# A change to a kernel

A Trainium2 kernel in raw Bass. Each change is traced through the code before it is run; then its result is given, and at the end why.

## The inputs

From the reference program:

~~~python
D_MODEL = 1024
BATCH = 1
SEQ = 128
DEPTH = 2
DEC_BATCH = 1
DEC_SEQ = 128
PAST_LEN = 128
GRID_W = 64
N_EVEN = (DEPTH + 1) // 2
N_ODD = DEPTH // 2
N_MOD = 6
NORM_EPS = 1e-6
HY_W = D_MODEL // 2
HY_ORDER = 2
HY_SHORT = 3
HY_EMB = 33
HY_BANDS = (HY_EMB - 1) // 2
HY_FFN = 64
HY_TARGET = 1e-2
HY_FAST = 0.3
HY_SLOW = 1.5
RW_W = D_MODEL // 2
RW_N = 64
RW_H = RW_W // RW_N
RW_WLORA = 32
RW_ALORA = 32
RW_GLORA = 96
RW_LN_EPS = 64e-5
RW_PROJ = 3 * RW_W + 2 * RW_WLORA + 2 * RW_ALORA + RW_GLORA
P_EVEN = 3 * HY_W + RW_PROJ
GD_H = 8
GD_DK = 128
GD_DV = 128
GD_QK = GD_H * GD_DK
GD_W = GD_H * GD_DV
GD_CONV = 3
GD_CHUNK = 64
P_ODD = 2 * GD_QK + 2 * GD_W + 4 * GD_H
D_FF = 2816
N_EXP = 8
TOP_K = 2
E_FF = 3584
kernel_name = 'hybrid_hyena_rwkv7_gdn_diffusion_step'
~~~

The reference program's inputs, by name, type and shape:

~~~text
x_prompt: float32 [1, 128, 1024]
x_sample: float32 [1, 128, 1024]
state_rwkv: float32 [1, 1, 2, 8, 64, 64]
state_gdn: float32 [1, 1, 2, 8, 128, 128]
c: float32 [1, 1024]
c_ctx: float32 [1024]
ada_w: float32 [2, 1024, 6144]
ada_b: float32 [2, 6144]
norm_mix_g: float32 [2, 1024]
norm_ffn_g: float32 [2, 1024]
final_norm_g: float32 [1024]
e_w_in: float32 [1, 1024, 3296]
e_hy_conv_w: float32 [1, 3, 1536]
e_hy_conv_b: float32 [1, 1536]
e_hf_w1: float32 [1, 33, 64]
e_hf_b1: float32 [1, 64]
e_hf_freq1: float32 [1, 64]
e_hf_w2: float32 [1, 64, 64]
e_hf_b2: float32 [1, 64]
e_hf_freq2: float32 [1, 64]
e_hf_w3: float32 [1, 64, 2048]
e_hy_bias: float32 [1, 2, 512]
e_rw_mu: float32 [1, 1760]
e_rw_w0: float32 [1, 2, 512]
e_rw_w2: float32 [1, 2, 32, 512]
e_rw_a0: float32 [1, 2, 512]
e_rw_a2: float32 [1, 2, 32, 512]
e_rw_g2: float32 [1, 96, 512]
e_rw_kk: float32 [1, 512]
e_rw_ka: float32 [1, 512]
e_rw_rk: float32 [1, 8, 64]
e_rw_ln_w: float32 [1, 512]
e_rw_ln_b: float32 [1, 512]
e_w_out: float32 [1, 1024, 1024]
e_ffn_w_in: float32 [1, 1024, 5632]
e_ffn_w_out: float32 [1, 2816, 1024]
o_w_in: float32 [1, 1024, 4128]
o_conv_w: float32 [1, 3, 3072]
o_A_log: float32 [1, 2, 8]
o_dt_bias: float32 [1, 2, 8]
o_norm_g: float32 [1, 128]
o_w_out: float32 [1, 1024, 1024]
o_router: float32 [1, 1024, 8]
o_moe_w_in: float32 [1, 8, 1024, 7168]
o_moe_w_out: float32 [1, 8, 3584, 1024]
~~~

## The kernel

This version passes the check below. Parts that the changes do not touch are left out, as marked.

~~~python
import math
from contextlib import ExitStack
import numpy as np
import concourse.bass as bass
from concourse import mybir
F32 = mybir.dt.float32
U8 = mybir.dt.uint8
I32 = mybir.dt.int32
ALU = mybir.AluOpType
ACT = mybir.ActivationFunctionType
AX = mybir.AxisListType
P = 128
T = 128
NS = 2
TT = NS * T
D = 1024
DC = D // P
HYC = 4
RWC = 4
RWN = 64
KAPPA = math.exp(-0.5)
# ... lines 22 to 28 left out
HB64 = P // 2
# ... lines 30 to 37 left out
FIRST = {}
_n = 0
for _name, _k in STREAM:
    FIRST[_name] = _n
# ... lines 42 to 72 left out
    row, col = i[:, None], i[None, :]
# ... lines 74 to 124 left out
    rr, cc = (tok // 64).astype(np.float32), (tok % 64).astype(np.float32)
# ... lines 126 to 129 left out
def program(nc, A, O):
    ctx = ExitStack()
    with ctx:
# ... lines 133 to 146 left out
            def last(self, eng, ins):
                self.n += 1
                ins.then_inc(self.sem, 1)
            def sync(self, eng):
                eng.wait_ge(self.sem, self.n)
        ps = [ctx.enter_context(nc.psum_tensor(f"bank{i}", [P, 512], F32)) for i in range(8)]
# ... lines 153 to 161 left out
        ARENA = (nc.SBUF_PARTITION_SIZE_BYTES - 16384 - 768 - 4 * (RING * TILE + DC * TT + NPARAM + NCONST[0] + 192 + 64 + TT + 256)
                 - NMASK) // 4 // 8 * 8
        arena = sb("arena", [P, ARENA])
        floats = [0]
# ... lines 166 to 176 left out
        def drop(to):
            floats[0] = to
        def pcol(name, i=0, n=None):
            o, k = PCOL[name]
            n = k - i if n is None else n
            return par[:, o + i:o + i + n]
        cons = {0: con0}
        def cc(name):
            g, o, k = CCOL[name]
            return cons[g][:, o:o + k]
        ident, ones, bones = cc("ident"), cc("ones"), cc("bones")
# ... lines 188 to 194 left out
        dve_link, act_link, pool_link = Link("dve_link"), Link("act_link"), Link("pool_link")
# ... lines 196 to 203 left out
        def feed(sp, upto):
            while feed.n < STREAM_TILES and BEFORE[feed.n] < upto:
                n = feed.n
                if BEFORE[n] >= 0:
                    sp.wait_ge(s_used, BEFORE[n] + 1)
                sp.dma_start(slot(n), A["stream"][n]).then_inc(s_slot[SLOT[n]], 16)
                feed.n += 1
        feed.n = 0
# ... lines 212 to 273 left out
        rwp = take(14, TT)
        yT = take(DC, TT)
        m_rw = floats[0]
        hT = take(DC, TT)
        HA = take(2, 512)
        HB = take(2, 512)
        cons[1] = take(NCONST[1])
        m_hy = floats[0]
# ... lines 282 to 295 left out
        s_silc, s_ada, s_adat, s_mod = sem("silu_c_ready"), sem("ada_copied"), sem("ada_transposed"), sem("mod_ready")
# ... lines 297 to 306 left out
        def pe_ada(pe, G):
            if G:
                pe.wait_ge(s_mod, G)
            for t in range(2):
                n = ADA_TILES[2 * G + t]
                arrived(pe, n)
                for j in range(DC):
                    for f in range(4):
                        mm = nc.tensor.matmul(ps[7][32 * f:32 * f + 32, t * P:(t + 1) * P], silc[:, j, :],
                                              tile_in(n)[:, j, f * P:(f + 1) * P], start=(j == 0), stop=(j == DC - 1),
                                              tile_position=(0, 32 * f))
                mm.then_inc(s_used, 1)
        def act_ada(act, G, buf):
            used(act, ADA_TILES[2 * G + 1])
            nc.scalar.activation(buf, ps[7][:, 0:TT], ACT.Copy).then_inc(s_ada, 1)
        def pe_ada_t(pe, G, buf):
            pe.wait_ge(s_ada, G + 1)
            for t in range(2):
                mm = nc.tensor.transpose(ps[7][:, t * P:(t + 1) * P], buf[:, t * P:(t + 1) * P], ident)
            mm.then_inc(s_adat, 1)
        def dve_ada(dve, G):
            dve.wait_ge(s_adat, G + 1)
            layer, m = G // 6, 8 * (G % 6)
            nc.vector.tensor_tensor(mod[:, layer, m:m + 8, :],
                                    ps[7][:, 0:TT].rearrange("p (m r) -> p m r", r=32)[:, :, 0:NS],
                                    pcol(f"ada_b{layer}")[:, m:m + 8].unsqueeze(2).broadcast_to([P, 8, 2]), ALU.add)\
                .then_inc(s_mod, 1)
        def used(eng, n):
            eng.wait_ge(s_used, n + 1)
        def dve_scl(dve, sub):
            layer, second = divmod(sub, 2)
            dve.wait_ge(s_mod, 6 * layer + 3 * second + 2)
            g = pcol(["gmix", "gffn"][second] + str(layer)).unsqueeze(2).broadcast_to([P, DC, 2])
            m = 24 * second + 8
            dve_link(dve, nc.vector.tensor_scalar(scl[:, sub], mod[:, layer, m:m + 8, :], 1.0, None, ALU.add))
            dve_link(dve, nc.vector.tensor_tensor(scl[:, sub], scl[:, sub], g, ALU.mult))
        with nc.Block() as block:
            @block.sync
            def _(sp):
                for dst, src in ((par[:], A["par"]), (con0[:], A["con0"]), (feats[:], A["feats"]), (hfw[:], A["hfw"])):
                    sp.dma_start(dst, src).then_inc(s_const, 16)
                for dst, src in ((xT[:], A["xT"]), (pos[:], A["pos"])):
                    sp.dma_start(dst, src).then_inc(s_par, 16)
                for dst, src in ((win[:].rearrange("p a c -> p (a c)"), A["window"]),
                                 (hbias[:].rearrange("p a c -> p (a c)"), A["hbias"].partition_broadcast(P)),
                                 (cons[1], A["con1"])):
                    sp.dma_start(dst, src).then_inc(s_win, 16)
                feed(sp, 0)
            @block.gpsimd
            def _(pool):
                nc.gpsimd.memset(silc[:], 0.0).then_inc(s_silc, 1)
# ... lines 358 to 396 left out
                    nc.tensor.matmul(ps[2 + o][:], cc("dft_c"), fsum[:, 0, o, :], start=True, stop=True).then_inc(s_ft, 1)
                    nc.tensor.matmul(ps[4 + o][:], cc("dft_s"), fsum[:, 1, o, :], start=True, stop=True).then_inc(s_ft, 1)
# ... lines 399 to 452 left out
        lora = arena[:, ARENA - 1024:ARENA - 512]
        s0 = arena[:, ARENA - 512:].rearrange("p (g c v) -> p g c v", g=2, c=4)
        assert floats[0] <= ARENA - 1024
        s_rwc = sem("rwkv_params_loaded")
        EC = 26
        def projected(eng, m, last, first, before=0):
# ... lines 459 to 464 left out
            def _(sp):
                sp.dma_start(mask_f, A["masks"]).then_inc(s_par, 16)
                for dst, src in ((lora, A["lora"]), (s0, A["s0rw"])):
                    sp.dma_start(dst, src).then_inc(s_rwc, 16)
                feed(sp, FIRST["even_in"] + EVEN_IN_TILES - 4)
            @block.gpsimd
            def _(pool):
                nc.gpsimd.memset(pad[:], 0.0).then_inc(s_pz, 1)
                pool.wait_ge(s_par, 48)
                nc.gpsimd.tensor_copy(masks[:], mask_f)
            @block.scalar
            def _(act):
                act.wait_ge(s_pz, 1)
                for m in range(EC):
                    projected(act, m, EC - 1, FIRST["even_in"])
                    if m >= 4:
                        act.wait_ge(s_pc, m - 3)
                    rows = 96 if m == EC - 1 else P
                    src = ps[m % 4][0:rows, 0:TT].rearrange("p (s t) -> p s t", s=NS)
                    nc.scalar.activation(pad[0:rows, m % 4, :, 1:T + 1], src, ACT.Copy).then_inc(s_pad, 1)
# ... lines 485 to 527 left out
        drop(m_u)
        vt = hT.rearrange("p j t -> p (j t)").rearrange("p (g s c) -> p g s c", g=2, s=NS)
        za = take(4, 512)
        sp_ab = take(2, 512)
        adac2 = take(TT)
# ... lines 533 to 609 stand in the diff
        NTX, NXU = (LEVELS - 2, LEVELS - 1), (LEVELS - 1, LEVELS - 2)
        blk = lambda h: slice(HB64 * h, HB64 * h + HB64)
        s_Z, s_Zs = ([sem(f"{n}{g}") for g in range(2)] for n in ("solved", "solution_copied"))
        class Inversion:
# ... lines 614 to 660 left out
            def dve_level(self, dve, r, l):
                for g in range(2):
# ... lines 663 to 667 left out
                    if l < LEVELS - 1 or g == 0:
                        dve.wait_ge(s_XU[g], r * NXU[g] + l)
                        dve.wait_ge(s_U[g], r * NU[g] + l)
                        nc.vector.copy_predicated(self.U[g], self.level_mask(1, l),
                                                  ps[2 + g][:, 0:4 * HB64].rearrange("p (q t) -> p q t", q=4)).then_inc(s_U[g], 1)
# ... lines 673 to 696 left out
            def solution_part(self, eng, r, g, k):
                rows = blk(g if k == 0 else 1 - g)
                dst = (self.H if k == 1 else self.Z)[g][rows].rearrange("p q v -> p (q v)")
                eng.wait_ge(s_Z[g], 3 * r + k + 1)
                return dst, ps[2 + g if k == 1 else g][rows, 0:4 * self.n]
            def act_solve(self, act, r):
                for k in range(3):
                    dst, src = self.solution_part(act, r, 0, k)
                    nc.scalar.activation(dst, src, ACT.Copy).then_inc(s_Zs[0], 1)
            def dve_solve(self, dve, r):
                for k in range(3):
                    dst, src = self.solution_part(dve, r, 1, k)
                    nc.vector.tensor_copy(dst, src).then_inc(s_Zs[1], 1)
# ... lines 710 to 720 stand in the diff
            n = math.prod(shape)
            ap = spare[:, spared[0]:spared[0] + n]
            spared[0] += n
# ... lines 724 to 740 stand in the diff
        g2 = AT[1].rearrange("p q k t -> p (q k t)")[0:96, 0:512]
        ybuf, std = take_spare(TT), take_spare(TT)
        RHS_LEVEL = 3
        s_zero = sem("scores_zeroed")
        s_kr, s_ksq, s_kss, s_krt = sem("kk_raw_ready"), sem("kk_squared"), sem("kk_sumsq_done"), sem("kk_root_done")
        s_tanh = sem("lora_tanh_done")
        s_lor, s_sg, s_Q, s_exp, s_unit = (sem("lora_done"), sem("sigmoids_done"), sem("decay_sums_ready"),
# ... lines 748 to 750 left out
        s_Y, s_Ys, s_S, s_Ss = sem("rw_out_done"), sem("rw_out_copied"), sem("rw_state_done"), sem("rw_state_copied")
        s_s0, s_bon, s_bss, s_bons = sem("s0_scaled"), sem("bonus_arg_ready"), sem("bonus_sum_done"), sem("bonus_ready")
# ... lines 753 to 765 left out
        def pe_out_proj(pe, first, src, sig, begun):
            for d in range(DC):
# ... lines 768 to 771 left out
                elif d % 2:
                    mm.then_inc(sig, 1)
        s_uk, s_kd = sem("unit_key_ready"), sem("keys_scaled")
        v3 = lambda ap: ap.rearrange("p (s t) -> p s t", s=NS)
# ... lines 776 to 781 stand in the diff
                feed(sp, FIRST["ada1"] + 12)
                sp.wait_ge(s_Y, RWC)
                sp.dma_start(g2, A["g2"]).then_inc(s_rwc, 16)
                sp.wait_ge(s_Ss, 8)
                sp.dma_start(O["srw"], sst).then_inc(s_stored, 16)
# ... lines 787 to 815 stand in the diff
                            pool.wait_ge(s_Z[g], 3 * c)
# ... lines 817 to 863 stand in the diff
                    if c:
                        act.wait_ge(s_S, 2 * c)
                    nc.scalar.activation(vtok.rearrange("p s t -> p (s t)"), ps[7][:, 256:512], ACT.Copy).then_inc(s_tks, 1)
                    for g in range(2):
                        act.wait_ge(s_tk, 3 * c + 2 + g)
                        nc.scalar.activation(bkt[g].rearrange("p a t -> p (a t)"), ps[6][:, TT:2 * TT], ACT.Copy).then_inc(s_tks, 1)
# ... lines 870 to 883 stand in the diff
                                nc.scalar.activation(Gs[g].rearrange("p q v -> p (q v)"), ps[7][:, g * TT:(g + 1) * TT], ACT.Copy)\
                                    .then_inc(s_Gs, 1)
# ... lines 886 to 892 stand in the diff
                square(RWC - 1)
                deviation(RWC - 1)
            @block.tensor
# ... lines 896 to 905 stand in the diff
                    nc.tensor.matmul(ps[6][:, 0:TT], bones, yT[:, 4 + c, :], start=True, stop=True).then_inc(s_mn, 1)
# ... lines 907 to 922 stand in the diff
                        pe.wait_ge(s_Ys, c)
                        pe.wait_ge(s_bons, c)
                    else:
                        pe.wait_ge(s_sg, 4)
# ... lines 927 to 929 left out
                    for g in range(2):
# ... lines 931 to 933 left out
                        pe.wait_ge(s_unit, k + 1)
                        pe.wait_ge(s_sg, 4 * (c + 1))
                        if k:
                            pe.wait_ge(s_sel, 6 * k)
                        if c and g == 0:
                            inv.solved(pe, c)
                            pe.wait_ge(s_Ss, 2 * c)
                        for s in range(NS):
                            tok = slice(s * T, (s + 1) * T)
                            for i in range(2):
                                for hh in range(2):
                                    nc.tensor.matmul(ps[2 * s + hh][:, i * TT:(i + 1) * TT].rearrange("p (a t) -> p a t", a=2),
                                                     bk[g][blk(hh), i, tok], ar[c % 2][g][blk(hh), :, tok], start=True, stop=True,
                                                     tile_position=(HB64 * hh, 0))
                        for s in range(NS):
                            for h in range(2):
                                part = slice(s * T + HB64 * h, s * T + HB64 * h + HB64)
                                for hh in range(2):
                                    mm = nc.tensor.matmul(ps[4 + hh][blk(h), s * HB64:(s + 1) * HB64], ar[c % 2][g][blk(hh), 0, part],
                                                          bk[g][blk(hh), 0, part], start=True, stop=True,
                                                          tile_position=(HB64 * hh, HB64 * h))
                        mm.then_inc(s_gen, 1)
                        pe.wait_ge(s_tks, 3 * c + 1 + g)
                        for i in range(2):
                            mm = nc.tensor.transpose(ps[6][:, TT + i * T:TT + (i + 1) * T], bk[g][:, i, 0:T], ident)
                        mm.then_inc(s_tk, 1)
                        for G in ada_groups(c, g):
# ... lines 961 to 967 stand in the diff
                    for l in range(1, LEVELS):
# ... lines 969 to 975 stand in the diff
                            mean(c - 1)
                        if l == 4 and c:
# ... lines 978 to 991 left out
                    inv.pe_solve(pe, c, Gs, lambda g: pe.wait_ge(s_Gs, 2 * c + g + 1), [AT[g][:, :, 0, :] for g in range(2)])
# ... lines 993 to 1004 left out
                    mm.then_inc(s_Y, 1)
# ... lines 1006 to 1010 left out
                    pe.wait_ge(s_bon, c + 1)
                    pe.wait_ge(s_Ys, c + 1)
                    nc.tensor.matmul(ps[6][:, TT:2 * TT], bones, bon[c % 2], start=True, stop=True).then_inc(s_bss, 1)
                pe_out_begin(pe, FIRST["even_out"], yT, 4, range(2))
                mean(RWC - 1)
                pe.wait_ge(s_tanh, 2)
                pe.wait_ge(s_rwc, 48)
                for c in range(RWC):
                    mm = nc.tensor.matmul(ps[4 + c // 2][:, (c % 2) * TT:(c % 2 + 1) * TT], g2[:, c * P:(c + 1) * P],
                                          rwp[0:96, 13, :], start=True, stop=True)
                mm.then_inc(s_gg, 1)
                variance(RWC - 1)
                pe.wait_ge(s_Ss, 2 * RWC)
                pe_out_begin(pe, FIRST["even_out"], yT, 4, range(2, DC))
# ... lines 1025 to 1038 stand in the diff
                    V.scalar_tensor_tensor(y, ps[6][:, 0:TT], -1 / 64.0, y, ALU.mult, ALU.add).then_inc(s_yc, 1)
                def norm(c):
                    y = yT[:, 4 + c, :]
                    dve.wait_ge(s_std, c + 1)
                    dve_link(dve, V.reciprocal(std, std))
# ... lines 1044 to 1059 stand in the diff
                    dve.wait_ge(s_exp, 4 * (k + 1))
                    dve.wait_ge(s_kd, k + 1)
# ... lines 1062 to 1067 left out
                    dve_link.last(dve, V.tensor_tensor(bk[g][:, 0, :], sgs[g], avs[g], ALU.mult))
                    V.tensor_tensor(bk[g][:, 1, :], sgs[g], kd[g], ALU.mult).then_inc(s_unit, 1)
                    if c >= 2:
                        dve.wait_ge(s_Y, c - 1)
# ... lines 1072 to 1081 stand in the diff
                for c in range(RWC):
                    r, vc = rwp[:, c, :], rwp[:, 8 + c, :]
                    def select(g):
# ... lines 1085 to 1092 left out
                        for hh in range(2):
                            V.copy_predicated(Ab[g][:, hh:4:2, :], selc[:, g, :].unsqueeze(1).broadcast_to([P, 2, HB64]),
                                              v3(ps[4 + hh][:, 0:T])).then_inc(s_sel, 1)
                    def first(g):
                        dve.wait_ge(s_sel, 6 * (2 * c + g + 1))
                        diag = [(blk(h), AT[g][blk(h), :, 0, blk(h)]) for h in range(2)]
                        whole = [(slice(0, P), Ab[g])]
                        low, up = (whole, diag) if g == 0 else (diag, whole)
# ... lines 1101 to 1107 stand in the diff
                        for G in ada_groups(c, g):
                            dve_ada(dve, G)
# ... lines 1110 to 1120 stand in the diff
                            unit(c + 1, 0)
                    inv.dve_solve(dve, c)
                    if c < RWC - 1:
                        unit(c + 1, 1)
                    dve.wait_ge(s_Y, c + 1)
                    V.tensor_copy(yT[:, 4 + c, :], ps[6][:, 0:TT]).then_inc(s_Ys, 1)
                    for g in range(2):
# ... lines 1128 to 1132 left out
                        ins.then_inc(s_Ss, 1)
                    dve.wait_ge(s_bss, c + 1)
# ... lines 1135 to 1147 left out
        def dve_residual(dve, sig, count, tile, layer, m):
            for b in range(4):
# ... lines 1150 to 1153 left out
                for d in (2 * b, 2 * b + 1):
                    for s in range(NS):
                        x = xT[:, d, s * T:(s + 1) * T]
                        ins = nc.vector.scalar_tensor_tensor(x, ps[b][:, (d % 2) * TT + s * T:(d % 2) * TT + (s + 1) * T],
# ... lines 1158 to 1169 left out
            def _(sp):
                feed(sp, FIRST["ffn"] + 17 - 4)
            @block.gpsimd
            def _(pool):
                pass
# ... lines 1175 to 1221 left out
            def _(dve):
                dve_residual(dve, s_op, 0, FIRST["even_out"] + 1, 0, 16)
                n1.dve(dve)
                for m in range(FC):
                    dve.wait_ge(s_sil, m + 1)
                    if m >= 8 and m % 4 == 0:
                        used(dve, FIRST["ffn"] + 3 * (m // 4 - 2) + 2)
                    nc.vector.tensor_tensor(act4[:, (m // 4) % 2, m % 4, :], ps[4 + m % 4][:, TT:2 * TT], sgt[:, m % 2, :],
                                            ALU.mult).then_inc(s_act, 1)
                dve_residual(dve, None, 0, FIRST["ffn"] + 16, 0, 40)
# ... lines 1232 to 1261 left out
            def _(sp):
                sp.dma_start(cons[2], A["con2"]).then_inc(s_c5, 16)
                sp.dma_start(gdrow.rearrange("p a c -> p (a c)"), A["gdrow"].partition_broadcast(P)).then_inc(s_c5, 16)
                feed(sp, FIRST["odd_in"] + ODD_IN_TILES - 4)
            @block.gpsimd
            def _(pool):
                nc.gpsimd.memset(pad, 0.0).then_inc(s_pz, 1)
# ... lines 1269 to 1393 left out
        inv = Inversion(T)
# ... lines 1395 to 1424 left out
        with nc.Block() as block:
# ... lines 1426 to 1570 left out
            def _(dve):
# ... lines 1572 to 1582 left out
                for i in range(PAIRS):
# ... lines 1584 to 1602 left out
                    for g in range(2):
                        dve.wait_ge(s_gm, 2 * i + g + 1)
                        for hh in range(2):
                            ins = V.tensor_tensor(Am[g][:, hh:4:2], kq[hh][:, :, 1], Dg[g][:, hh:4:2], ALU.mult)
                        ins.then_inc(s_bt, 1)
                    for g in range(2):
                        for hh in range(2):
                            ins = V.tensor_tensor(QK[g][:, hh:4:2], kq[hh][:, :, 0], Dg[g][:, hh:4:2], ALU.mult)
                        ins.then_inc(s_qk, 1)
                    for g in range(2):
                        dve.wait_ge(s_btt, 2 * i + g + 1)
                        for q in range(4):
                            s, hh = divmod(q, 2)
                            c = 8 * g + h0 + hh
                            ins = V.scalar_tensor_tensor(Am[g][:, q], ps[BT_BANK[g]][:, q * T:(q + 1) * T], nbe[:, s, c:c + 1],
# ... lines 1618 to 1691 left out
            def _(sp):
                feed(sp, STREAM_TILES)
                sp.wait_ge(s_plan, ORDER_KNOWN)
                feed_first_expert(sp, sp.value_load(order[0:1, 0:1], min_val=0, max_val=NE - 1))
            @block.gpsimd
            def _(pool):
                nc.gpsimd.memset(moe, 0.0)
            @block.scalar
            def _(act):
                n3.act_squares(act, 9)
                n3.act_root(act, ps[4])
                for k in range(4):
                    act.wait_ge(s_ht, k + 1)
                    nc.scalar.activation(htok[:, k // 2, 512 * (k % 2):512 * (k % 2) + 512], ps[k][:], ACT.Copy).then_inc(s_htc, 1)
                act.wait_ge(s_xn, 2)
                nc.scalar.activation(lv[:, 2], lv[:, 1], ACT.Exp).then_inc(s_e5, 1)
# ... lines 1708 to 1801 left out
        floats[0] = m_experts
# ... lines 1803 to 2089 left out
            def _(pool):
                pass
            @block.scalar
            def _(act):
                overflow = more(act)
                act_pass(act, main)
                with act.If(overflow > 0):
                    act.wait_ge(main.acc, main.base + 4 * NE)
                    act_pass(act, rest)
                    act.wait_ge(rest.acc, rest.base + 4 * NE)
                n4.act_squares(act, 13)
                n4.act_root(act, ps[0])
            @block.tensor
            def _(pe):
                overflow = more(pe)
                pe_pass(pe, main)
                with pe.If(overflow > 0):
                    pe.wait_ge(main.acc, main.base + 4 * NE)
                    pe_pass(pe, rest)
                    pe.wait_ge(rest.acc, rest.base + 4 * NE)
                n4.pe(pe, ps[0])
# ... lines 2111 to 2135 left out
        at = 0
# ... lines 2137 to 2229 left out
~~~

## The check

Each version is built for the chip and then run in the instruction-level simulator with its race detector on. The run must end, and the outputs must be finite and agree with the reference within bounds. A version can fail by a data race, a semaphore race, a deadlock, NaN or inf, wrong values, a read of memory that it has not written, or a refusal by the build. The simulator fills memory that was never written with NaN and refuses most reads of bytes that still belong to an earlier tile.

## Change 1, to the kernel above

~~~diff
--- before.py
+++ after.py
@@ -533,77 +533,6 @@
         s_tr, s_vt, s_z, s_y, s_zt = (sem("hy_transposed"), sem("hy_token_major"), sem("hy_dft_done"),
                                       sem("hy_spectrum_ready"), sem("hy_time_done"))
         s_z1 = sem("hy_gated")
-        with nc.Block() as block:
-            @block.sync
-            def _(sp):
-                feed(sp, FIRST["ada0b"] + 8 - 4)
-            @block.gpsimd
-            def _(pool):
-                pass
-            @block.scalar
-            def _(act):
-                for k in range(4):
-                    act.wait_ge(s_tr, k + 1)
-                    nc.scalar.activation(vt[:, k // 2, k % 2, :], ps[k][:], ACT.Copy).then_inc(s_vt, 1)
-                for k in range(4):
-                    act_ada(act, 2 + k, adac2)
-            @block.tensor
-            def _(pe):
-                for k in range(4):
-                    g, s = divmod(k, 2)
-                    for c in range(HYC):
-                        mm = nc.tensor.transpose(ps[k][:, c * P:(c + 1) * P], u[:, 4 * g + c, s * T:(s + 1) * T], ident)
-                    mm.then_inc(s_tr, 1)
-                for o in range(2):
-                    for s in range(NS):
-                        k = 2 * o + s
-                        if o == 0:
-                            pe.wait_ge(s_vt, s + 1)
-                        else:
-                            pe.wait_ge(s_z1, s + 1)
-                        if k >= 1:
-                            pe.wait_ge(s_y, k)
-                        if k == 0:
-                            pe.wait_ge(s_vt, 2)
-                        nc.tensor.matmul(ps[4][:], cc("dft_c"), vt[:, 0, s, :], start=True, stop=True)
-                        nc.tensor.matmul(ps[5][:], cc("dft_s"), vt[:, 0, s, :], start=True, stop=True).then_inc(s_z, 1)
-                        pe_ada(pe, 2 + k)
-                        pe.wait_ge(s_y, k + 1)
-                        if o == 0:
-                            nc.tensor.matmul(ps[s][:], cc("inv_c"), sp_ab[:, 0, :], start=True, stop=False)
-                            nc.tensor.matmul(ps[s][:], cc("inv_s"), sp_ab[:, 1, :], start=False, stop=True)\
-                                .then_inc(s_zt, 1)
-                        else:
-                            for c in range(HYC):
-                                out = ps[s][:, c * P:(c + 1) * P]
-                                nc.tensor.matmul(out, sp_ab[:, 0, c * P:(c + 1) * P], cc("inv_c"), start=True, stop=False)
-                                mm = nc.tensor.matmul(out, sp_ab[:, 1, c * P:(c + 1) * P], cc("inv_s"),
-                                                      start=False, stop=True)
-                            mm.then_inc(s_zt, 1)
-                        pe_ada_t(pe, 2 + k, adac2)
-            @block.vector
-            def _(dve):
-                for o in range(2):
-                    for s in range(NS):
-                        k = 2 * o + s
-                        dve.wait_ge(s_z, k + 1)
-                        for i, (bank, h) in enumerate(((ps[4], HA), (ps[5], HB), (ps[4], HB), (ps[5], HA))):
-                            dve_link.last(dve, nc.vector.tensor_tensor(za[:, i, :], bank[:], h[:, o, :], ALU.mult))
-                        dve_link.sync(dve)
-                        if k >= 1:
-                            dve.wait_ge(s_zt, k)
-                        dve_link(dve, nc.vector.tensor_tensor(sp_ab[:, 0, :], za[:, 0, :], za[:, 1, :], ALU.subtract))
-                        nc.vector.tensor_tensor(sp_ab[:, 1, :], za[:, 2, :], za[:, 3, :], ALU.add).then_inc(s_y, 1)
-                        dve.wait_ge(s_zt, k + 1)
-                        if o == 0:
-                            dve.wait_ge(s_vt, 4)
-                            nc.vector.tensor_tensor(vt[:, 0, s, :], ps[s][:], vt[:, 1, s, :], ALU.mult).then_inc(s_z1, 1)
-                        else:
-                            dve_link(dve, nc.vector.tensor_tensor(
-                                yT[:, 0:4, s * T:(s + 1) * T], ps[s][:].rearrange("p (c t) -> p c t", c=4),
-                                u[:, 8:12, s * T:(s + 1) * T], ALU.mult))
-                        dve_ada(dve, 2 + k)
-                dve_scl(dve, 1)
         s_id, s_T, s_U = ([sem(f"{n}{g}") for g in range(2)] for n in ("identity_set", "T_level_done", "U_level_done"))
         s_X, s_Xs, s_TX, s_XU = ([sem(f"{n}{g}") for g in range(2)] for n in ("AT_done", "AT_copied", "TAT_done", "TATt_done"))
         NT, NU = (LEVELS - 1, LEVELS), (LEVELS, LEVELS - 1)
@@ -710,11 +639,10 @@
             def solved(self, eng, r):
                 for g in range(2):
                     eng.wait_ge(s_Zs[g], 3 * r)
+        m_scan = floats[0]
         drop(m_rw)
         m_keep = floats[0]
         inv = Inversion(RWN)
-        AT = [take(4, 4, T) for _ in range(2)]
-        Ab = [take(4, HB64) for _ in range(2)]
         spare = ring[:, SPARE, :]
         spared = [0]
         def take_spare(*shape):
@@ -724,17 +652,28 @@
             assert spared[0] <= TILE
             names = "abc"[:len(shape)]
             return ap.rearrange(f"p ({' '.join(names)}) -> p {' '.join(names)}", **{names[i]: shape[i] for i in range(len(shape))})
-        ar = [[take(2, TT) for _ in range(2)], [take_spare(2, TT) for _ in range(2)]]
         bk = [take(2, TT) for _ in range(2)]
         bkt = [take(2, T) for _ in range(2)]
         vtok = take(NS, T)
+        Ab = [take(4, HB64) for _ in range(2)]
+        assert floats[0] <= m_hy
+        drop(m_hy)
+        ar0 = [take(2, TT) for _ in range(2)]
+        kk, ksq = take(TT), take(TT)
+        kd = [take(TT) for _ in range(2)]
+        assert floats[0] <= m_hy + 8 * TT
+        drop(m_hy + 8 * TT)
+        AT = [take(4, 4, T) for _ in range(2)]
+        assert floats[0] <= m_scan
+        drop(m_scan)
         Qs, Ws, sgs, avs = ([take(TT) for _ in range(2)] for _ in range(4))
-        kk, ksq, knm = take(TT), take_spare(TT), take_spare(TT)
-        bon, kd = [take(TT), take_spare(TT)], [take_spare(TT) for _ in range(2)]
-        Gs, Zs = [take_spare(4, RWN) for _ in range(2)], inv.Z
-        s0s = [[take(2, RWN) for _ in range(2)], [take_spare(2, RWN) for _ in range(2)]]
         hp = [take(NS) for _ in range(2)]
         eh = [[take(NS) for _ in range(2)] for _ in range(2)]
+        ar = [ar0, [take_spare(2, TT) for _ in range(2)]]
+        knm = ksq
+        bon = [take_spare(TT) for _ in range(2)]
+        Gs, Zs = [take_spare(4, RWN) for _ in range(2)], inv.Z
+        s0s = [[take_spare(2, RWN) for _ in range(2)] for _ in range(2)]
         assert floats[0] <= ARENA - 1024
         sst = s0
         y4 = yT[:, 4:8, :].rearrange("p c t -> p (c t)")
@@ -776,6 +715,179 @@
         def ada_groups(c, g):
             k = {(0, 0): 0, (0, 1): 1, (1, 0): 2, (1, 1): 3, (2, 0): 4, (3, 0): 5}.get((c, g))
             return [] if k is None else [6 + k]
+        def key_bank(c):
+            return ps[7][:, 256:512] if c else ps[6][:, 0:TT]
+        def lora_bank(c, g, i):
+            return ps[4 + 2 * g + i][:, 0:TT] if c else ps[2 + g][:, i * TT:(i + 1) * TT]
+        def keys(pool, c, g):
+            kc, r, av, b = rwp[:, 4 + c, :], rwp[:, c, :], avs[g], bon[c % 2]
+            pool.wait_ge(s_sg, 4 * c + 2 * g + 2)
+            pool.wait_ge(s_uk, c + 1)
+            if c:
+                pool.wait_ge(s_unit, 2 * c)
+            else:
+                pool.wait_ge(s_rwc, 32)
+            pool_link(pool, nc.gpsimd.tensor_scalar(kd[g], av, -1.0, pcol("ka", c, 1), ALU.add, ALU.mult))
+            pool_link(pool, nc.gpsimd.tensor_tensor(av, av, kk, ALU.mult))
+            pool_link(pool, nc.gpsimd.tensor_tensor(kd[g], kd[g], kc, ALU.mult))
+            nc.gpsimd.tensor_tensor(kd[g], kd[g], kc, ALU.add).then_inc(s_kd, 1)
+            if g == 1:
+                pool.wait_ge(s_kd, 2 * c + 2)
+                if c >= 2:
+                    pool.wait_ge(s_bss, c - 1)
+                pool_link(pool, nc.gpsimd.tensor_tensor(b, kd[0], kd[1], ALU.add))
+                pool_link(pool, nc.gpsimd.tensor_scalar(b, b, pcol("rk", c, 1), None, ALU.mult))
+                nc.gpsimd.tensor_tensor(b, b, r, ALU.mult).then_inc(s_bon, 1)
+        def key_squares(act, c):
+            act.wait_ge(s_kr, c + 1)
+            nc.scalar.activation(ksq, kk, ACT.Square).then_inc(s_ksq, 1)
+        def key_norm(act, c):
+            act.wait_ge(s_kss, c + 1)
+            nc.scalar.activation(knm, key_bank(c), ACT.Sqrt).then_inc(s_krt, 1)
+        def sigmoids(act, c):
+            act.wait_ge(s_lor, c + 1)
+            if c:
+                act.wait_ge(s_unit, 2 * c)
+            for g in range(2):
+                for i, (dst, bias) in enumerate(((sgs, "w0"), (avs, "a0"))):
+                    nc.scalar.activation(dst[g], lora_bank(c, g, i), ACT.Sigmoid, bias=pcol(bias, 4 * g + c, 1))\
+                        .then_inc(s_sg, 1)
+        def decays(act, c, g):
+            act.wait_ge(s_Q, 2 * c + g + 1)
+            if c >= 2:
+                act.wait_ge(s_Y, c - 1)
+                act.wait_ge(s_Ss, 2 * (c - 1))
+            incl, excl, sign = (Qs[0], Ws[0], -KAPPA) if g == 0 else (Ws[1], Qs[1], KAPPA)
+            a = ar[c % 2][g]
+            nc.scalar.activation(a[:, 0, :], excl, ACT.Exp, scale=sign).then_inc(s_exp, 1)
+            nc.scalar.activation(a[:, 1, :], incl, ACT.Exp, scale=sign).then_inc(s_exp, 1)
+            nc.scalar.activation(sgs[g], incl, ACT.Exp, scale=-sign).then_inc(s_exp, 1)
+            nc.scalar.activation(eh[c % 2][g], hp[g], ACT.Exp, scale=-KAPPA).then_inc(s_exp, 1)
+        def key_sum(pe, c):
+            pe.wait_ge(s_ksq, c + 1)
+            if c:
+                pe.wait_ge(s_mod, 6 + (2 * c if c < 3 else 5))
+            nc.tensor.matmul(key_bank(c), bones, ksq, start=True, stop=True).then_inc(s_kss, 1)
+        def lora_products(pe, c):
+            for g in range(2):
+                for i in range(2):
+                    b = 64 * i + 32 * g
+                    mm = nc.tensor.matmul(lora_bank(c, g, i), lora[b:b + 32, c * P:(c + 1) * P],
+                                          rwp[b:b + 32, 12, :], start=True, stop=True, tile_position=(b, 0))
+            mm.then_inc(s_lor, 1)
+        def raw_key(dve, c):
+            nc.vector.tensor_scalar(kk, rwp[:, 4 + c, :], pcol("kk", c, 1), None, ALU.mult).then_inc(s_kr, 1)
+        def unit_key(dve, c):
+            dve.wait_ge(s_krt, c + 1)
+            dve_link(dve, nc.vector.tensor_scalar(knm, knm, 1e-12, None, ALU.max))
+            dve_link(dve, nc.vector.reciprocal(knm, knm))
+            nc.vector.tensor_tensor(kk, kk, knm, ALU.mult).then_inc(s_uk, 1)
+            dve.wait_ge(s_uk, c + 1)
+        def sums(dve, c, g):
+            k = 2 * c + g
+            Q, W, sg = Qs[g], Ws[g], sgs[g]
+            dve.wait_ge(s_sg, 2 * (k + 1))
+            if c:
+                dve.wait_ge(s_exp, 4 * (k - 1))
+            dve_link(dve, nc.vector.tensor_tensor_scan(Q, cc("reset"), sg, 0.0, ALU.mult, ALU.add))
+            dve_link(dve, nc.vector.tensor_scalar(hp[g], v3(Q)[:, :, T - 1], 0.5, None, ALU.mult))
+            dve_link(dve, nc.vector.tensor_tensor(v3(Q), v3(Q), hp[g].unsqueeze(2).broadcast_to([P, NS, T]), ALU.subtract))
+            nc.vector.tensor_tensor(W, Q, sg, ALU.subtract).then_inc(s_Q, 1)
+        with nc.Block() as block:
+            @block.sync
+            def _(sp):
+                feed(sp, FIRST["ada0b"] + 8 - 4)
+            @block.gpsimd
+            def _(pool):
+                for g in range(2):
+                    keys(pool, 0, g)
+            @block.scalar
+            def _(act):
+                for k in range(4):
+                    act.wait_ge(s_tr, k + 1)
+                    nc.scalar.activation(vt[:, k // 2, k % 2, :], ps[k][:], ACT.Copy).then_inc(s_vt, 1)
+                nc.scalar.activation(rwp[0:64, 12, :], rwp[0:64, 12, :], ACT.Tanh).then_inc(s_tanh, 1)
+                nc.scalar.activation(rwp[0:96, 13, :], rwp[0:96, 13, :], ACT.Sigmoid).then_inc(s_tanh, 1)
+                key_squares(act, 0)
+                sigmoids(act, 0)
+                act_ada(act, 2, adac2)
+                key_norm(act, 0)
+                act_ada(act, 3, adac2)
+                decays(act, 0, 0)
+                act_ada(act, 4, adac2)
+                decays(act, 0, 1)
+                act_ada(act, 5, adac2)
+            @block.tensor
+            def _(pe):
+                for k in range(4):
+                    g, s = divmod(k, 2)
+                    for c in range(HYC):
+                        mm = nc.tensor.transpose(ps[k][:, c * P:(c + 1) * P], u[:, 4 * g + c, s * T:(s + 1) * T], ident)
+                    mm.then_inc(s_tr, 1)
+                for o in range(2):
+                    for s in range(NS):
+                        k = 2 * o + s
+                        if o == 0:
+                            pe.wait_ge(s_vt, s + 1)
+                        else:
+                            pe.wait_ge(s_z1, s + 1)
+                        if k >= 1:
+                            pe.wait_ge(s_y, k)
+                        if k == 0:
+                            pe.wait_ge(s_vt, 2)
+                        nc.tensor.matmul(ps[4][:], cc("dft_c"), vt[:, 0, s, :], start=True, stop=True)
+                        nc.tensor.matmul(ps[5][:], cc("dft_s"), vt[:, 0, s, :], start=True, stop=True).then_inc(s_z, 1)
+                        if k == 0:
+                            pe.wait_ge(s_rwc, 32)
+                            pe.wait_ge(s_tanh, 1)
+                            pe.wait_ge(s_vt, 4)
+                            lora_products(pe, 0)
+                            key_sum(pe, 0)
+                        pe_ada(pe, 2 + k)
+                        pe.wait_ge(s_y, k + 1)
+                        if o == 0:
+                            nc.tensor.matmul(ps[s][:], cc("inv_c"), sp_ab[:, 0, :], start=True, stop=False)
+                            nc.tensor.matmul(ps[s][:], cc("inv_s"), sp_ab[:, 1, :], start=False, stop=True)\
+                                .then_inc(s_zt, 1)
+                        else:
+                            for c in range(HYC):
+                                out = ps[s][:, c * P:(c + 1) * P]
+                                nc.tensor.matmul(out, sp_ab[:, 0, c * P:(c + 1) * P], cc("inv_c"), start=True, stop=False)
+                                mm = nc.tensor.matmul(out, sp_ab[:, 1, c * P:(c + 1) * P], cc("inv_s"),
+                                                      start=False, stop=True)
+                            mm.then_inc(s_zt, 1)
+                        pe_ada_t(pe, 2 + k, adac2)
+            @block.vector
+            def _(dve):
+                dve.wait_ge(s_tr, 4)
+                raw_key(dve, 0)
+                for o in range(2):
+                    for s in range(NS):
+                        k = 2 * o + s
+                        dve.wait_ge(s_z, k + 1)
+                        for i, (bank, h) in enumerate(((ps[4], HA), (ps[5], HB), (ps[4], HB), (ps[5], HA))):
+                            dve_link.last(dve, nc.vector.tensor_tensor(za[:, i, :], bank[:], h[:, o, :], ALU.mult))
+                        dve_link.sync(dve)
+                        if k >= 1:
+                            dve.wait_ge(s_zt, k)
+                        dve_link(dve, nc.vector.tensor_tensor(sp_ab[:, 0, :], za[:, 0, :], za[:, 1, :], ALU.subtract))
+                        nc.vector.tensor_tensor(sp_ab[:, 1, :], za[:, 2, :], za[:, 3, :], ALU.add).then_inc(s_y, 1)
+                        dve.wait_ge(s_zt, k + 1)
+                        if o == 0:
+                            dve.wait_ge(s_vt, 4)
+                            nc.vector.tensor_tensor(vt[:, 0, s, :], ps[s][:], vt[:, 1, s, :], ALU.mult).then_inc(s_z1, 1)
+                        else:
+                            dve_link(dve, nc.vector.tensor_tensor(
+                                yT[:, 0:4, s * T:(s + 1) * T], ps[s][:].rearrange("p (c t) -> p c t", c=4),
+                                u[:, 8:12, s * T:(s + 1) * T], ALU.mult))
+                        dve_ada(dve, 2 + k)
+                        if k == 0:
+                            sums(dve, 0, 0)
+                        elif k == 1:
+                            unit_key(dve, 0)
+                        elif k == 2:
+                            sums(dve, 0, 1)
+                dve_scl(dve, 1)
         with nc.Block() as block:
             @block.sync
             def _(sp):
@@ -787,29 +899,8 @@
                 sp.wait_ge(s_stored, 16)
             @block.gpsimd
             def _(pool):
-                def keys(c, g):
-                    kc, r, av, b = rwp[:, 4 + c, :], rwp[:, c, :], avs[g], bon[c % 2]
-                    pool.wait_ge(s_sg, 4 * c + 2 * g + 2)
-                    pool.wait_ge(s_uk, c + 1)
-                    if c:
-                        pool.wait_ge(s_unit, 2 * c)
-                    else:
-                        pool.wait_ge(s_rwc, 32)
-                    pool_link(pool, nc.gpsimd.tensor_scalar(kd[g], av, -1.0, pcol("ka", c, 1), ALU.add, ALU.mult))
-                    pool_link(pool, nc.gpsimd.tensor_tensor(av, av, kk, ALU.mult))
-                    pool_link(pool, nc.gpsimd.tensor_tensor(kd[g], kd[g], kc, ALU.mult))
-                    nc.gpsimd.tensor_tensor(kd[g], kd[g], kc, ALU.add).then_inc(s_kd, 1)
-                    if g == 1:
-                        pool.wait_ge(s_kd, 2 * c + 2)
-                        if c >= 2:
-                            pool.wait_ge(s_bss, c - 1)
-                        pool_link(pool, nc.gpsimd.tensor_tensor(b, kd[0], kd[1], ALU.add))
-                        pool_link(pool, nc.gpsimd.tensor_scalar(b, b, pcol("rk", c, 1), None, ALU.mult))
-                        nc.gpsimd.tensor_tensor(b, b, r, ALU.mult).then_inc(s_bon, 1)
                 for part in (s0s[0][0], AT[0], Ab[0], s0s[0][1], AT[1], Ab[1], s0s[1][0], s0s[1][1]):
                     nc.gpsimd.memset(part, 0.0).then_inc(s_zero, 1)
-                for g in range(2):
-                    keys(0, g)
                 for c in range(RWC):
                     for g in range(2):
                         if c:
@@ -817,47 +908,15 @@
                         inv.pool_reset(pool, g)
                     for g in range(2):
                         if c < RWC - 1:
-                            keys(c + 1, g)
+                            keys(pool, c + 1, g)
             @block.scalar
             def _(act):
-                nc.scalar.activation(rwp[0:64, 12, :], rwp[0:64, 12, :], ACT.Tanh).then_inc(s_tanh, 1)
-                nc.scalar.activation(rwp[0:96, 13, :], rwp[0:96, 13, :], ACT.Sigmoid).then_inc(s_tanh, 1)
-                def key_squares(c):
-                    act.wait_ge(s_kr, c + 1)
-                    nc.scalar.activation(ksq, kk, ACT.Square).then_inc(s_ksq, 1)
-                def key_norm(c):
-                    act.wait_ge(s_kss, c + 1)
-                    nc.scalar.activation(knm, ps[7][:, 256:512], ACT.Sqrt).then_inc(s_krt, 1)
                 def square(c):
                     act.wait_ge(s_yc, c + 1)
                     nc.scalar.activation(ybuf, yT[:, 4 + c, :], ACT.Square).then_inc(s_ysq, 1)
                 def deviation(c):
                     act.wait_ge(s_vr, c + 1)
                     nc.scalar.activation(std, ps[6][:, TT:2 * TT], ACT.Sqrt, scale=1 / 64.0, bias=cc("lneps")).then_inc(s_std, 1)
-                def sigmoids(c):
-                    act.wait_ge(s_lor, c + 1)
-                    if c:
-                        act.wait_ge(s_unit, 2 * c)
-                    for g in range(2):
-                        for i, (dst, bias) in enumerate(((sgs, "w0"), (avs, "a0"))):
-                            nc.scalar.activation(dst[g], ps[4 + 2 * g + i][:, 0:TT], ACT.Sigmoid, bias=pcol(bias, 4 * g + c, 1))\
-                                .then_inc(s_sg, 1)
-                def decays(c, g):
-                    act.wait_ge(s_Q, 2 * c + g + 1)
-                    if c >= 2:
-                        act.wait_ge(s_Y, c - 1)
-                        act.wait_ge(s_Ss, 2 * (c - 1))
-                    incl, excl, sign = (Qs[0], Ws[0], -KAPPA) if g == 0 else (Ws[1], Qs[1], KAPPA)
-                    a = ar[c % 2][g]
-                    nc.scalar.activation(a[:, 0, :], excl, ACT.Exp, scale=sign).then_inc(s_exp, 1)
-                    nc.scalar.activation(a[:, 1, :], incl, ACT.Exp, scale=sign).then_inc(s_exp, 1)
-                    nc.scalar.activation(sgs[g], incl, ACT.Exp, scale=-sign).then_inc(s_exp, 1)
-                    nc.scalar.activation(eh[c % 2][g], hp[g], ACT.Exp, scale=-KAPPA).then_inc(s_exp, 1)
-                key_squares(0)
-                key_norm(0)
-                sigmoids(0)
-                for g in range(2):
-                    decays(0, g)
                 for c in range(RWC):
                     more_keys = c < RWC - 1
                     act.wait_ge(s_tk, 3 * c + 1)
@@ -870,14 +929,14 @@
                         for G in ada_groups(c, g):
                             act_ada(act, G, adac3)
                     if more_keys:
-                        key_squares(c + 1)
-                        key_norm(c + 1)
+                        key_squares(act, c + 1)
+                        key_norm(act, c + 1)
                     for l in range(1, LEVELS):
                         inv.act_level(act, c, l)
                         if l == 1 and more_keys:
-                            sigmoids(c + 1)
+                            sigmoids(act, c + 1)
                         if l == 3 and more_keys:
-                            decays(c + 1, 0)
+                            decays(act, c + 1, 0)
                         if l == RHS_LEVEL:
                             act.wait_ge(s_G, 2 * c + 2)
                             for g in range(2):
@@ -886,7 +945,7 @@
                         if l == 4 and c:
                             square(c - 1)
                         if l == 4 and more_keys:
-                            decays(c + 1, 1)
+                            decays(act, c + 1, 1)
                         if l == 5 and c:
                             deviation(c - 1)
                     inv.act_solve(act, c)
@@ -896,10 +955,6 @@
             def _(pe):
                 pe.wait_ge(s_rwc, 32)
                 pe.wait_ge(s_tanh, 1)
-                def unit_key(c):
-                    pe.wait_ge(s_ksq, c + 1)
-                    pe.wait_ge(s_mod, 6 + (2 * c if c < 3 else 5))
-                    nc.tensor.matmul(ps[7][:, 256:512], bones, ksq, start=True, stop=True).then_inc(s_kss, 1)
                 def mean(c):
                     pe.wait_ge(s_Ys, c + 1)
                     pe.wait_ge(s_bons, c + 1)
@@ -907,16 +962,6 @@
                 def variance(c):
                     pe.wait_ge(s_ysq, c + 1)
                     nc.tensor.matmul(ps[6][:, TT:2 * TT], bones, ybuf, start=True, stop=True).then_inc(s_vr, 1)
-                def lora_products(c):
-                    for g in range(2):
-                        for i in range(2):
-                            b = 64 * i + 32 * g
-                            mm = nc.tensor.matmul(ps[4 + 2 * g + i][:, 0:TT], lora[b:b + 32, c * P:(c + 1) * P],
-                                                  rwp[b:b + 32, 12, :], start=True, stop=True, tile_position=(b, 0))
-                    mm.then_inc(s_lor, 1)
-                unit_key(0)
-                pe.wait_ge(s_krt, 1)
-                lora_products(0)
                 for c in range(RWC):
                     if c:
                         pe.wait_ge(s_U[1], c * NU[1])
@@ -961,7 +1006,7 @@
                             pe_ada(pe, G)
                             pe_ada_t(pe, G, adac3)
                     if c < RWC - 1:
-                        unit_key(c + 1)
+                        key_sum(pe, c + 1)
                     pe.wait_ge(s_tks, 3 * c + 3)
                     pe.wait_ge(s_sel, 6 * (2 * c + 2))
                     up = lambda g, q, h: AT[0][blk(h), q, 0, blk(h)] if g == 0 else Ab[1][blk(h), q]
@@ -969,7 +1014,7 @@
                         inv.pe_level(pe, c, l, up)
                         if l == 1 and c < RWC - 1:
                             pe.wait_ge(s_krt, c + 2)
-                            lora_products(c + 1)
+                            lora_products(pe, c + 1)
                         if l == 3 and c < RWC - 1:
                             pe.wait_ge(s_sg, 4 * (c + 2))
                         if l == 3 and c:
@@ -1025,14 +1070,6 @@
             @block.vector
             def _(dve):
                 V = nc.vector
-                def raw_key(c):
-                    V.tensor_scalar(kk, rwp[:, 4 + c, :], pcol("kk", c, 1), None, ALU.mult).then_inc(s_kr, 1)
-                def unit_key(c):
-                    dve.wait_ge(s_krt, c + 1)
-                    dve_link(dve, V.tensor_scalar(knm, knm, 1e-12, None, ALU.max))
-                    dve_link(dve, V.reciprocal(knm, knm))
-                    V.tensor_tensor(kk, kk, knm, ALU.mult).then_inc(s_uk, 1)
-                    dve.wait_ge(s_uk, c + 1)
                 def centre(c):
                     y = yT[:, 4 + c, :]
                     dve.wait_ge(s_mn, c + 1)
@@ -1044,16 +1081,6 @@
                     dve_link(dve, V.tensor_tensor(y, y, std, ALU.mult))
                     dve_link(dve, V.tensor_scalar(y, y, pcol("lnw", c, 1), pcol("lnb", c, 1), ALU.mult, ALU.add))
                     dve_link.last(dve, V.tensor_tensor(y, y, rwp[:, c, :], ALU.add))
-                def sums(c, g):
-                    k = 2 * c + g
-                    Q, W, sg = Qs[g], Ws[g], sgs[g]
-                    dve.wait_ge(s_sg, 2 * (k + 1))
-                    if c:
-                        dve.wait_ge(s_exp, 4 * (k - 1))
-                    dve_link(dve, V.tensor_tensor_scan(Q, cc("reset"), sg, 0.0, ALU.mult, ALU.add))
-                    dve_link(dve, V.tensor_scalar(hp[g], v3(Q)[:, :, T - 1], 0.5, None, ALU.mult))
-                    dve_link(dve, V.tensor_tensor(v3(Q), v3(Q), hp[g].unsqueeze(2).broadcast_to([P, NS, T]), ALU.subtract))
-                    V.tensor_tensor(W, Q, sg, ALU.subtract).then_inc(s_Q, 1)
                 def unit(c, g):
                     k = 2 * c + g
                     r, a, e, z = rwp[:, c, :], ar[c % 2][g], eh[c % 2][g], s0s[c % 2][g]
@@ -1072,10 +1099,6 @@
                     for hh in range(2):
                         rows = slice(64 * hh, 64 * hh + 64)
                         V.tensor_scalar(z[rows, hh, :], s0[rows, g, c, :], e[rows, 1:2], None, ALU.mult).then_inc(s_s0, 1)
-                raw_key(0)
-                unit_key(0)
-                for g in range(2):
-                    sums(0, g)
                 dve.wait_ge(s_rwc, 32)
                 for g in range(2):
                     unit(0, g)
@@ -1101,7 +1124,7 @@
                         inv.dve_first(dve, c, g, low, up)
                     if c < RWC - 1:
                         dve.wait_ge(s_unit, 2 * c + 2)
-                        raw_key(c + 1)
+                        raw_key(dve, c + 1)
                     for g in range(2):
                         select(g)
                         first(g)
@@ -1110,11 +1133,11 @@
                     for l in range(1, LEVELS):
                         inv.dve_level(dve, c, l)
                         if l == 1 and c < RWC - 1:
-                            unit_key(c + 1)
+                            unit_key(dve, c + 1)
                         if l == 2 and c < RWC - 1:
-                            sums(c + 1, 0)
+                            sums(dve, c + 1, 0)
                         if l == 3 and c < RWC - 1:
-                            sums(c + 1, 1)
+                            sums(dve, c + 1, 1)
                         if l == 3 and c:
                             centre(c - 1)
                         if l == 4 and c < RWC - 1:
~~~

### Trace

1. Hunks in order.
 - The old hyena block is removed and reinserted further down, extended.
 - Layout: `m_scan` is recorded. `Ab`, `bk`, `bkt`, `vtok` now lie below `m_hy`. `ar0`, `kk`, `ksq`, `kd` go to `m_hy`..`m_hy + 8 * TT`, and `AT` from there to `m_scan`. `Qs, Ws, sgs, avs`, `hp`, `eh` go above it. `knm = ksq`; both `bon` and all `s0s` go to the ring slot `SPARE`.
 - Helpers become shared functions; `key_bank(0)` is `ps[6][:, 0:TT]`, and `lora_bank(0, g, i)` is `ps[2 + g][:, i * TT:(i + 1) * TT]`.
 - The new hyena block runs the RWKV preparation of chunk 0 on all engines.
 - The RWKV block loses those chunk-0 calls; later calls gain an engine argument.

2. Layout sizes. `ar0` takes 2·2·TT = 1024 floats, `kk`+`ksq` 512, `kd` 512: 2048 = 8·TT, exactly the asserted limit. `AT` takes 2·2048 = 4096. If `u` is 12·TT at `m_hy` (its allocation is left out), the region after 8·TT holds u[8:12] 1024, `za` 2048, `sp_ab` 1024, `adac2` 256: 4352, enough. The sum against `ARENA - 1024` cannot be formed. The spare slot falls from 3584 to 3072 floats: ar[1] 1024, bon 512, Gs 512, s0s 512, ybuf and std 512.

3. Does writing into u[:, 0:8] hit a pending transpose? `dve.wait_ge(s_tr, 4)` precedes `raw_key(dve, 0)`, and s_tr reaches 4 only when all sixteen transposes (4·g + c, so u[0..7]) are complete. `ksq` follows s_kr, `ar[0]` follows s_Q, `kd` follows s_uk; all descend from DVE past that wait. u[8:12] is still read at o = 1, but `AT` is first written in the next block. Closed under the assumption about `u`.

4. Can the interleaving deadlock?
 - k=0: PE passes s_vt 4 and s_tanh 1, issues the LoRA products (s_lor 1) and `key_sum` (s_kss 1). ACT runs `sigmoids` (s_sg 4), then `act_ada(2)`. PE `pe_ada_t(2)` then gets s_ada 3. DVE does `dve_ada(2)`, then `sums(0,0)`: s_Q 1.
 - k=1: ACT `key_norm` gives s_krt 1, and `act_ada(3)` gives s_ada 4. DVE finishes `dve_ada(3)` and `unit_key`: s_uk 1. ACT `decays(0,0)` needs only s_Q 1.
 - k=2: `act_ada(4)`, `dve_ada(4)`, `sums(0,1)`: s_Q 2.
 - k=3: `decays(0,1)`, then `act_ada(5)`, which PE's last transpose needs.
 No cycle appears.

5. Is `knm = ksq` safe? `key_norm` writes it after s_kss, when the matmul reading `ksq` is done. `unit_key` waits s_krt. The next `key_squares` waits on s_kr from a `raw_key` later in the DVE queue, itself behind the s_unit wait; before that, `unit_key` ends in `dve.wait_ge(s_uk, c + 1)`, so its read of `knm` is complete. Ordered.

6. Do the new PSUM targets meet other engines? Banks 2 and 3 are read by ACT's third and fourth `vt` copies; PE has `pe.wait_ge(s_vt, 4)` before the products. The sigmoids read after s_lor, carried by the last product, and matmuls complete in program order. The rest of the block uses banks 0, 1, 4, 5, 7 on other engines; bank 6 holds only the key sum, read after s_kss. Between engines this closes.

7. Do the four products conflict with each other? The loop gives b = 64·i + 32·g with `tile_position=(b, 0)` on 32 rows:
 - g=0,i=0: row tile 0, bank 2, columns 0:256;
 - g=0,i=1: row tile 64, bank 2, columns 256:512;
 - g=1,i=0: row tile 32, bank 3, columns 0:256;
 - g=1,i=1: row tile 96, bank 3, columns 256:512.
 Outputs cover all 128 partitions, so each pair shares bank and all quadrants. The old code wrote `ps[4 + 2 * g + i]`: four row tiles, four banks; the path for c > 0 still does. The score matmuls also keep each row tile (hh) in its own bank, `ps[2 * s + hh]`, `ps[4 + hh]`.
 The Trainium skill's page on PSUM says that different row tiles may not access one bank at the same time, that software must synchronise them, and that two such writes of one tiling mode into one bank × quadrant raise the collision error. Its TensorE page says matmuls on distinct row groups run concurrently, starting about 4 ns apart. Program order on PE therefore does not separate them: only the fourth product carries an increment, and no wait stands between the first two, which are issued back to back. Likewise the third and fourth. This is a bank conflict on every schedule. Disjoint columns do not help, and `start=True` is irrelevant since each product is a complete group.

8. Is the spare slot free in the hyena block? Of what that block touches, only `bon[0]` lies in `spare`: formerly `take(TT)`, now `take_spare(TT)`. `keys(pool, 0, 1)` writes it after s_uk 1, so after `dve_ada(3)`, which orders it after PE's tiles for G=2 and 3 (ada0b tiles 0..3). Tiles for G=4 and 5 are read at k=2 and 3 with nothing ordering them against Pool. Whether SLOT puts any of those in `SPARE` is left out. Formerly spare buffers were first written in the RWKV block; a second possible race, undecided.

9. Other first reads. `avs` and `sgs` are written by ACT's sigmoids before s_sg counts 4. `keys(pool, 0, g)` waits s_sg 2 or 4 and s_uk. Tanh precedes the products through s_tanh 1, and `lora` through s_rwc 32. The later `variance`/`g2` use of s_tanh 2 keeps its increment. GpSimd touches only SBUF operands in `keys`. The RWKV block's zeroing of `s0s`, `AT`, `Ab` precedes use through s_zero, whose waits are in lines partly left out. Nothing there fails.

10. Weighing. Step 7 stands on printed lines and occurs early, at k=0; step 8 is only possible and would fall under the same letter. Deadlock, stale data and wrong addresses found no support. The forecast is that the check reports a PSUM bank conflict between the LoRA products of different row tiles in banks 2 and 3; the doubt is whether the detector tracks two writes of one engine.

Verdict before the run: it fails with a data race (chance of passing: 30 in 100).

### Result

The version failed with a data race.

~~~text
PsumBankConflict: PSUM bank conflict (core 0): PE WRITE(bank2) and the earlier PE WRITE(bank2) both use PSUM bank 2, partitions 0-31, and nothing orders them: the earlier instruction is PE instruction #381 and engine PE is only synchronized with PE instructions through #378. PSUM collision: two Tensor Engine matmuls from different row tiles (stationary operands at SBUF partitions 0 and 64, tiling mode 32x128) write the same PSUM bank quadrant (partitions 0-127 and 0-127) without ordering. The PE array runs different row tiles of one tiling mode concurrently; on trn2 this is NRT error 1004 (PSUM_COLLISION) at 4 or more fp32 columns per matmul and silently wrong sums at 1-2 columns.
Prior Instruction I-1038 :  PE Matmult wait:S[hy_token_major]>=4 out=[dt.float32@bank2_set:[[512, 128], [1, 256]]] in=[dt.float32@arena_set+3072:[[19920, 32], [1, 256]], dt.float32@arena_set+18896:[[19920, 32], [1, 128]]] start_tensor_calc=True stop_tensor_calc=True tile_size=(32, 128) tile_position=(0, 0) 
Current Instruction I-1039 :  PE Matmult out=[dt.float32@bank2_set+256:[[512, 128], [1, 256]]] in=[dt.float32@arena_set+1277952:[[19920, 32], [1, 256]], dt.float32@arena_set+1293776:[[19920, 32], [1, 128]]] start_tensor_calc=True stop_tensor_calc=True tile_size=(32, 128) tile_position=(64, 0) 
~~~

## Trying a fix

Step 7 found it: instructions I-1038 and I-1039 are the LoRA products of row tiles 0 and 64 in bank2, from the new `lora_bank`. A repair needs one bank per row tile and, for a borrowed bank 0 or 1, a wait on the sigmoids before reuse.

~~~diff
--- before.py
+++ after.py
@@ -719,5 +719,5 @@
             return ps[7][:, 256:512] if c else ps[6][:, 0:TT]
         def lora_bank(c, g, i):
-            return ps[4 + 2 * g + i][:, 0:TT] if c else ps[2 + g][:, i * TT:(i + 1) * TT]
+            return ps[(4 if c else 0) + 2 * g + i][:, 0:TT]
         def keys(pool, c, g):
             kc, r, av, b = rwp[:, 4 + c, :], rwp[:, c, :], avs[g], bon[c % 2]
@@ -845,4 +845,5 @@
                             key_sum(pe, 0)
                         pe_ada(pe, 2 + k)
+                        pe.wait_ge(s_sg, 4)
                         pe.wait_ge(s_y, k + 1)
                         if o == 0:
~~~

Banks 0 to 3 are free once `s_vt` reaches 4, so each product gets its own. The wait for `s_sg` 4 keeps the inverse transform out of banks 0 and 1 until ACT has read them. ACT's sigmoids need only `s_kr` and `s_lor`, both already on their way, so no cycle arises. The open risk is step 8: `bon[0]` in `SPARE` may meet an unread ada0b tile, which the first fault would have hidden. Chance of passing: 77 in 100.

The patched version failed with a data race.

~~~text
RaceCondition: Single-core race (core 0)
WRITE(ring) without proper synchronization with prior op WRITE(ring) that updates slot4_loaded to 48, but this WRITE only waited on slot4_loaded >= 32. The prior op is SDMA packets on HWDGE queue of SP (qSPDynamicHW) engines 0,1,2,3,4,5,6,7,8,9,10,11,12,13,14,15 (#30 on engine 0).
Prior Instruction I-939 :  SP DMACopy wait:S[tiles_used]>=12 out=[dt.float32@ring_set+16384:[[28672, 128], [1, 4096]]] in=[dt.float32@in_stream_set+9437184:[[4096, 128], [1, 4096]]] queue=qSPDynamicHW mode=Copy oob_is_err=True cce_op=AluOpType.bypass single_packet=False ant_dge_precooked=True  update:S[slot4_loaded]+=16
[cut]
~~~

### A second try, on top of the first

The run shows the bank conflict gone and a fault it hid, left open in step 8. The message is cut before the current instruction. The prior one, I-939, loads a stream tile into slot 4 of `ring`: 16384 / 4096 is 4, and 9437184 / (128 * 4096) is tile 18. The only compute write of the hyena block into the spare slot is `bon[0]`, moved to `take_spare(TT)` and written by `keys(pool, 0, 1)`. So slot 4 is likely `SPARE`, and tile 18 likely the last tile of G = 5, `ADA_TILES[11]`. That Pool write follows `s_uk` 1, which is behind `dve_ada(dve, 3)` but not behind `pe_ada(pe, 5)`. Pool must wait until PE has used `ADA_TILES[11]`; that also covers the load. Moving `bon[0]` would need arena room that no printed line proves.

~~~diff
--- before.py
+++ after.py
@@ -733,4 +733,6 @@
             nc.gpsimd.tensor_tensor(kd[g], kd[g], kc, ALU.add).then_inc(s_kd, 1)
             if g == 1:
+                if c == 0:
+                    used(pool, ADA_TILES[11])
                 pool.wait_ge(s_kd, 2 * c + 2)
                 if c >= 2:
~~~

PE waits for the tile's arrival before reading it, and its `s_used` increment follows the last read, so Pool then writes `bon[0]` behind both. PE reaches that increment with no help from Pool: nothing in the hyena block waits on `s_kd` or `s_bon`, so no cycle forms. `bon[1]` is first written a block later. What remains is the identity of tile 18, the left-out tables, and any fault in the RWKV block not yet reached. Chance of passing: 84 in 100.

The patched version passed the check.

The run confirms the two patches together, with no hunk tested alone; the patched version was not run on a chip. They cure both faults. Given up is some overlap: PE waits for the sigmoids before the inverse transforms, and `bon[0]` waits for G = 5. The second try's "nothing in the hyena block waits on `s_kd`" is false: `keys` does, on Pool's own increments. The first try's "A repair needs one bank per row tile" is too strict: a wait between two products of one bank would also order them. That `SPARE` is slot 4 and that `ADA_TILES[11]` is tile 18 are inferred, since their tables are left out and the message is cut before the current instruction.

## Why change 1 failed

Two rules decide the case. The skill's PSUM page and the message give the first: different row tiles of one tiling mode may not write one bank and quadrant at once, and the message reports such a pair at disjoint columns. Before the change, `ps[4 + 2 * g + i]` kept one bank per row tile.

The second rule is that a compute write into a ring slot must be ordered with the loads and reads of the slot's tiles. A write that borrows the slot after a tile comes after that tile's load has landed and after its last read. Before the change `bon[0]` was `take(TT)`, in the arena, and the spare buffers were first written in the RWKV block. The change put `bon[0]` in the slot and its write one block earlier, behind `s_uk` 1 and the other waits of `keys`, none of which covers the tiles for G=4 and 5.

A chip would be harmed by the first fault: 256 fp32 columns are past the 4 at which that page and the message give error 1004.

The trace in hindsight. Step 7 decided the first failure, with the right banks, row tiles and columns.

The result settles step 10's doubt: the detector does track two PE writes. The first try's run then fits step 8, whose fault the first one had hidden: a write into a ring slot raced with the load of a tile. The cut message does not show which instruction made that write, and step 8 spoke of PE's reads where the message reports the load. The patched version closes that exposure with `used(pool, ADA_TILES[11])` before `bon[0]` is written, and its pass fits the reading that the tile belongs to G=5, though `SLOT` and `SPARE` are not printed. Step 2's assumed `u` and step 9's part-hidden s_zero waits also rest on left-out lines.

To carry over. When a change moves small-K matmuls with different row `tile_position` to other PSUM banks, check that no two row tiles of one tiling mode share a bank and quadrant without a wait or an explicit drain between them; disjoint columns and program order on PE are not enough. When it also moves a buffer into a ring slot or writes it earlier, check that every load and read of the tiles before it in that slot comes before the write, and that any later load of the slot comes after the buffer's last use.
